# A change to a kernel

A Trainium2 kernel in Tile. Each change is traced through the code before it is run; then its result is given, and at the end why.

## The inputs

From the reference program:

~~~python
D_MODEL = 1024
BATCH = 1
SEQ = 512
DEPTH = 1
MIX_WIDTH = D_MODEL
GMLP_WIDTH = MIX_WIDTH // 2
RWKV_WIDTH = MIX_WIDTH - GMLP_WIDTH
HEAD_DIM = 64
GMLP_HEADS = GMLP_WIDTH // HEAD_DIM
RWKV_HEADS = RWKV_WIDTH // HEAD_DIM
CHUNK = 128
DECAY_LORA = 32
ICLR_LORA = 32
GATE_LORA = 96
RWKV_PROJ = 3 * RWKV_WIDTH + DECAY_LORA + ICLR_LORA + GATE_LORA
IN_WIDTH = 2 * GMLP_WIDTH + RWKV_PROJ
N_GROUPS = 4
EXPERTS_PER_GROUP = 8
N_EXPERTS = N_GROUPS * EXPERTS_PER_GROUP
TOP_K = 2
EXPERT_HIDDEN = 512
MOE_BLOCK = 128
RMS_EPS = 1e-6
LN_EPS = 1e-5
GN_EPS = 64e-5
DEPTH_2 = 2
PLE_DIM = 256
N_EVEN = (DEPTH_2 + 1) // 2
N_ODD = DEPTH_2 // 2
SSD_HEADS = 16
SSD_HEAD_DIM = 64
SSD_INNER = SSD_HEADS * SSD_HEAD_DIM
SSD_GROUPS = 2
SSD_HPG = SSD_HEADS // SSD_GROUPS
SSD_STATE = 128
SSD_CONV = 4
SSD_CHUNK = 128
SSD_XBC = SSD_INNER + 2 * SSD_GROUPS * SSD_STATE
SC_DIM = 1024
SC_CONV = 3
MIX_IN = SSD_INNER + SSD_XBC + SSD_HEADS + 3 * SC_DIM
MIX_OUT = SSD_INNER + SC_DIM
def setup_inputs(seed=0):
    out = dict(first_inputs(seed))
    for name, value in second_inputs(seed + 1).items():
        if name != "x":
            out[name + "_2"] = value
    return out
def setup_inputs(seed=0):
    import zlib
    import numpy as np
    out = dict(_drawn_inputs(seed))
    spreads = {}
    factors = {'ada_b': 4.974,
     'norm1_g': 3.462,
     'gmlp_ln_w': 7.621,
     'gmlp_ln_b': 29.05,
     'gmlp_bs': 3.46,
     'rwkv_w2': 6.962,
     'rwkv_a0': 2.727,
     'rwkv_k_k': 26.138,
     'rwkv_k_a': 5.449,
     'rwkv_gn_w': 27.071,
     'rwkv_gn_b': 46.335,
     'norm2_g': 3.524,
     'router_group_b': 8.0,
     'router_expert_b': 22.628,
     'ssd_conv_b_2': 8.0,
     'ssd_d_2': 4.399,
     'ssd_norm_w_2': 29.595,
     'b_qkv_2': 8.0,
     'attn_sinks_2': 8.0,
     'b_o_2': 5.052,
     'b_ple_gate_2': 8.0}
    for name, (base, spread) in spreads.items():
        noise = np.random.default_rng([zlib.crc32(name.encode()), seed]).standard_normal(out[name].shape)
        drawn = base * np.exp(spread * noise) if base else spread * noise
        out[name] = jnp.asarray(drawn.astype(out[name].dtype))
    for name, factor in factors.items():
        out[name] = (out[name] * factor).astype(out[name].dtype)
    return out
~~~

## The kernel

This version passes the check below. Parts that the changes do not touch are left out, as marked.

~~~python
import math
from contextlib import ExitStack
from itertools import zip_longest
import numpy as np
import concourse.bass as bass
import concourse.tile as tile
from concourse import mybir
F32 = mybir.dt.float32
F32R = mybir.dt.float32r
BF16 = mybir.dt.bfloat16
I32 = mybir.dt.int32
U32 = mybir.dt.uint32
AF = mybir.ActivationFunctionType
OP = mybir.AluOpType
AX = mybir.AxisListType
PSUM = bass.MemoryType.PSUM
T = 512
WT = 1024
D = 1024
DC = D // 128
E05 = math.exp(-0.5)
ALPHA = 4.0 ** 0.25
PV = {}
_pv_n = 0
def _pv(name, cols):
    global _pv_n
    PV[name] = (_pv_n, cols)
    _pv_n += cols
# ... lines 29 to 36 left out
NPV = _pv_n
_zr = 1024
WIN_GROUPS = [np.arange(_zr + 1536, _zr + 1664), np.arange(_zr + 1568, _zr + 1696)]
# ... lines 40 to 43 left out
WIN_HEAD = [((0, 1), range(4)), ((2, 3), range(4)), ((4,), range(8)), ((0, 1), range(4, 8)), ((2, 3), range(4, 8))]
WOUT_A = 6
def k_split(n, kk=8):
    return [min(WT // n, kk - k) for k in range(0, kk, WT // n)]
def pack_cols(w, groups):
    out = []
    for g in groups:
        k = 0
        for kt in k_split(len(g), w.shape[0] // 128):
            out.append(w[k * 128:(k + kt) * 128][:, g].reshape(kt, 128, len(g)).transpose(1, 0, 2).reshape(128, -1))
            k += kt
    return np.concatenate(out, axis=1)
CONST = {}
def _const_array(which):
    p = np.arange(128)[:, None]
    q = np.arange(128)[None, :]
    ph, q64 = p % 64, np.arange(64)[None, :]
    row = lambda v: np.broadcast_to(np.asarray(v, np.float32)[None, :], (128, len(v)))
    if which == "c0":
        parts = [("ident", (p == q)), ("ones", np.ones((128, 128))), ("su", (p <= q))]
# ... lines 64 to 74 left out
    elif which == "c2":
        parts = [
            ("before", (p < q)),
            ("io128", row(np.arange(128))),
            ("io16", row(np.arange(16))),
            ("io32", row(np.arange(32))),
            ("io4b", row(np.arange(4) - 4)),
            ("io8b", row(np.arange(8) - 8)),
            ("tok", np.arange(4)[None, :] * 128 + p),
        ]
# ... lines 85 to 92 left out
CONSTS = {n: _const_array(n) for n in ("c0", "c1", "c2", "c3")}
QPERM = np.concatenate([np.arange(64 * h, 64 * h + 64) for c_ in range(2) for i_ in range(4)
# ... lines 95 to 98 left out
    def pv(v):
        return np.asarray(v).reshape(-1, 128).T
# ... lines 101 to 148 left out
class Core:
    def __init__(self, tc, ctx, A):
        self.tc, self.nc, self.A, self.ctx = tc, tc.nc, A, ctx
        nc = self.nc
        pool = lambda **k: ctx.enter_context(tc.tile_pool(**k))
        self.cp = pool(name="cp", bufs=1)
        self.psx = None
        self.pvt = self.cp.tile([128, NPV], F32, name="pvt")
        nc.sync.dma_start(self.pvt, A["pv"])
        self.cst = {}
        self.const("c0", self.cp)
    def const(self, n, pool):
        self.cst[n] = pool.tile([128, CONSTS[n].shape[1]], F32, name="cst_" + n)
        self.nc.sync.dma_start(self.cst[n], self.A[n])
    def c(self, n):
        w, o, m = CONST[n]
        return self.cst[w][:, o:o + m]
    def pv(self, n, i=None):
        o, m = PV[n]
        return self.pvt[:, o:o + m] if i is None else self.pvt[:, o + i:o + i + 1]
    def open_x(self):
        self.xs = ExitStack()
        self.xp = self.xs.enter_context(self.tc.tile_pool(name="xp", bufs=1, side="right", reuse_waits="tile"))
        self.x = self.xp.tile([128, DC, T], F32, name="x")
    def close_x(self):
        self.xs.close()
    def banks(self, **n):
        if self.psx:
            self.psx.close()
        self.psx = ExitStack()
        self.ctx.push(self.psx)
        self.psp = {k: self.psx.enter_context(self.tc.tile_pool(name="ps_" + k, bufs=v, space=PSUM))
                    for k, v in n.items()}
    def weights(self, es, raw, hi, lo):
        self.raw, self.hip, self.lop = ([es.enter_context(self.tc.tile_pool(name=n, bufs=b, reuse_waits="tile"))]
                                        for n, b in (("raw", raw), ("hip", hi), ("lop", lo)))
    def mm(self):
        return self.psp["mm"].tile([128, T], F32, name="mm")
    def aux(self, tag="aux"):
        return self.psp[tag].tile([128, T], F32, name=tag)
    def wtile(self, pools, dt, name):
        return pools[0].tile([128, WT], dt, name=name)
    def load(self, src, kt, n):
        r = self.wtile(self.raw, F32, "raw")
        self.nc.sync.dma_start(r[:, :kt * n].rearrange("p (k n) -> p k n", k=kt), src)
        return r, kt, n
    def conv(self, r, kt, n):
        nc = self.nc
        m = kt * n
        hi, lo = self.wtile(self.hip, F32R, "whi"), self.wtile(self.lop, F32R, "wlo")
        nc.scalar.activation(hi[:, :m], r[:, :m], AF.Copy)
        nc.vector.tensor_tensor(lo[:, :m], r[:, :m], hi[:, :m], op=OP.subtract)
        return [(hi[:, i * n:(i + 1) * n], lo[:, i * n:(i + 1) * n]) for i in range(kt)]
    def prep(self, src, kt, n):
        return self.conv(*self.load(src, kt, n))
    def prep_cols(self, w, c0, n, k0=0, kn=None):
        kn = kn or w.shape[0] // 128
        per = WT // n
        out = []
        k = k0
        while k < k0 + kn:
            kt = min(per, k0 + kn - k)
            out += self.prep(w[k * 128:(k + kt) * 128, c0:c0 + n].rearrange("(k p) n -> p k n", p=128), kt, n)
            k += kt
        return out
    def mm3(self, ps, w, xh, xl, start, stop):
        nc = self.nc
        h, l = w
        nc.tensor.matmul(ps, h, xh, start=start, stop=False)
        nc.tensor.matmul(ps, h, xl, start=False, stop=False)
        nc.tensor.matmul(ps, l, xh, start=False, stop=stop)
    def split(self, src, xh, xl):
        self.nc.scalar.activation(xh, src, AF.Copy)
        self.nc.vector.tensor_tensor(xl, src, xh, op=OP.subtract)
    def linear(self, ws, x, evac, k_outer=False):
        n = ws[0][0].shape[1]
        nm = n // 128
        K = len(ws)
# ... lines 227 to 234 left out
        else:
            for m in range(nm):
# ... lines 237 to 239 left out
                evac(m, ps)
    def rsqrt(self, v, r0, tmp=None):
        nc = self.nc
        nc.scalar.activation(r0, v, AF.Abs_reciprocal_sqrt)
        if tmp is None:
            nc.vector.tensor_tensor(v, v, r0, op=OP.mult)
            nc.vector.scalar_tensor_tensor(v, v, -0.5, r0, op0=OP.mult, op1=OP.mult)
        else:
            nc.scalar.activation(tmp, r0, AF.Square)
            nc.vector.scalar_tensor_tensor(v, v, -0.5, tmp, op0=OP.mult, op1=OP.mult)
        nc.vector.scalar_tensor_tensor(r0, v, 1.5, r0, op0=OP.add, op1=OP.mult)
        return r0
class Weave:
    HOP = 0.15
    def __init__(self):
        self.now, self.done, self.tasks, self.beats, self.free = 0.0, set(), [], [], dict(v=0.0, a=0.0)
    def add(self, name, gen, after=(), pace=None, lead=0.0):
        self.tasks.append(dict(name=name, gen=gen, after=set(after), ready=None, pace=pace, lead=lead))
    def beat(self, gen, start, period):
        self.beats.append([start, period, gen])
    def then(self, ops):
        at = self.now
        for op in ops.split():
            at = max(at + self.HOP, self.free[op[0]]) + float(op[1:])
            self.free[op[0]] = at
        return at + self.HOP if ops else at
# ... lines 266 to 277 left out
                    t["ready"] = self.now
            t = min(can, key=lambda t: t["ready"] - (t["lead"] if t["ready"] <= self.now else 0.0))
            self.now = max(self.now, t["ready"])
            r = next(t["gen"], None)
            if r is None:
                self.tasks.remove(t)
                self.done.add(t["name"])
            elif isinstance(r, str):
                t["after"].add(r)
            else:
                self.now += r[0]
                t["ready"] = t["ready"] + t["pace"] if t["pace"] else self.then(r[1])
                if len(r) > 2:
                    self.then(r[2])
    def end(self):
        for b in self.beats:
            for _ in b[2] or ():
                pass
def rms(K, t, xs, out):
    nc, c = K.nc, K.c
    ss = K.aux()
    for k in range(DC):
        sq = t(k % 2)
        nc.scalar.activation(sq, xs[k], AF.Square)
        nc.tensor.matmul(ss, c("ones"), sq, start=(k == 0), stop=(k == DC - 1))
    v = t(2)
    nc.vector.tensor_scalar(v, ss, 1.0 / D, 1e-6, op0=OP.mult, op1=OP.add)
    r = K.rsqrt(v, t(3), t(0))
    for k in range(DC):
        nc.vector.tensor_tensor(out(k), xs[k], r, op=OP.mult)
def first(K, dbg):
    tc, nc, A = K.tc, K.nc, K.A
    K.banks(mm=2, aux=2, inv=1, ix=1, it=1, seq=1)
    es = ExitStack()
    K.weights(es, 3, 3, 3)
    pool = lambda **k: es.enter_context(tc.tile_pool(**k))
    act = pool(name="act", bufs=8)
    er = ExitStack()
    rw = er.enter_context(tc.tile_pool(name="rw", bufs=1))
    rw2 = er.enter_context(tc.tile_pool(name="rw2", bufs=3))
    rt_ = ExitStack()
    rt = rt_.enter_context(tc.tile_pool(name="rt", bufs=2))
    t = lambda n: rt.tile([128, T], F32, name="s_" + n, bufs=2)
    pvt = K.pvt
    K.const("c1", rw)
    c, pv = K.c, K.pv
    xin = []
    for h in range(2):
        for i in range(4):
            k = 4 * h + i
            xt = act.tile([128, T], F32, name="xl")
            nc.sync.dma_start(xt, A["xT"][128 * k:128 * k + 128, :])
            xin.append(xt)
    mod = K.cp.tile([128, 48], F32, name="mod")
    def ada_half(f):
        acc = rw.tile([128, 512], F32, name="acc")
        pr = K.aux("seq")
        for k in range(8):
            r1, r2 = t(("cs", "kk")[k % 2]), t(("sg", "a")[k % 2])
            for r, o in ((r1, 512 * f), (r2, 1024 + 512 * f)):
                nc.sync.dma_start(r, A["ada_w"][k * 128:(k + 1) * 128, o:o + 512])
            if k == 0:
                nc.vector.tensor_scalar(acc, r1, pv("c", 0), None, op0=OP.mult)
            else:
                nc.vector.scalar_tensor_tensor(acc, r1, pv("c", k), acc, op0=OP.mult, op1=OP.add)
            nc.tensor.matmul(pr[:1], pv("c", k), r2, start=(k == 0), stop=(k == 7))
            yield
        row = t("e1")
        nc.scalar.activation(row[:1], pr[:1], AF.Copy)
        pm = K.aux()
        for i in range(4):
            nc.tensor.matmul(pm[:, i:i + 1], acc[:, i * 128:(i + 1) * 128], c("ones")[:, :1], start=True, stop=True)
        for i in range(4):
            nc.tensor.matmul(pm[:, 4 + i:5 + i], row[:1, i * 128:(i + 1) * 128], c("ones")[:1, :1],
                             start=True, stop=True)
        nc.vector.tensor_tensor(mod[:, :16].rearrange("p (m f i) -> p m f i", m=2, f=2)[:, :, f],
                                pm[:, :8].rearrange("p (m i) -> p m i", m=2),
                                pv("ada_b")[:, :16].rearrange("p (m f i) -> p m f i", m=2, f=2)[:, :, f], op=OP.add)
    def ada_steps(c0, n):
        acc = rw.tile([128, n], F32, name="acc")
        for k in range(8):
            r, _, _ = K.load(A["ada_w"][k * 128:(k + 1) * 128, None, c0:c0 + n], 1, n)
            if k == 0:
                nc.vector.tensor_scalar(acc, r[:, :n], pv("c", 0), None, op0=OP.mult)
            else:
                nc.vector.scalar_tensor_tensor(acc, r[:, :n], pv("c", k), acc, op0=OP.mult, op1=OP.add)
            yield 0, 0
        ps = K.aux()
        m = n // 128
        for i in range(m):
            nc.tensor.matmul(ps[:, i:i + 1], acc[:, i * 128:(i + 1) * 128], c("ones")[:, :1], start=True, stop=True)
        o = c0 // 128
        nc.vector.tensor_tensor(mod[:, o:o + m], ps[:, :m], pv("ada_b")[:, o:o + m], op=OP.add)
    h = []
    def modulate(f):
        G = K.cp.tile([128, 4], F32, name=f"nG{f}")
        nc.vector.scalar_tensor_tensor(G, mod[:, 8 + 4 * f:12 + 4 * f], 1.0, pv("norm1_g")[:, 4 * f:4 * f + 4],
                                       op0=OP.add, op1=OP.mult)
        for i in range(4):
            k = 4 * f + i
            xn = nt_(k % 2)
            if k % 2:
                nc.scalar.activation(xn, xin[k], AF.Identity, scale=G[:, i:i + 1], bias=mod[:, k:k + 1])
            else:
                nc.vector.tensor_scalar(xn, xin[k], G[:, i:i + 1], mod[:, k:k + 1], op0=OP.mult, op1=OP.add)
            xh = act.tile([128, T], F32R, name="xh")
            xl = act.tile([128, T], F32R, name="xl")
            K.split(xn, xh, xl)
            h.append((xh, xl))
    nt_ = lambda i: t(("bt", "dm", "kt", "e1")[i])
    rms(K, nt_, xin, lambda k: xin[k])
    for _ in ada_half(0):
        pass
    off = [0]
    for g in WIN_GROUPS:
        off.append(off[-1] + len(g) * 8)
    def win_head(i):
        return K.prep(A["w_in"][:, i * WT:(i + 1) * WT].rearrange("p (k n) -> p k n", k=8), 8, 128)
    def win(g):
        n = len(WIN_GROUPS[g])
        ws, o = [], off[g]
        for kt in k_split(n):
            ws += K.prep(A["w_in"][:, o:o + kt * n].rearrange("p (k n) -> p k n", k=kt), kt, n)
            o += kt * n
        return ws
    def wout(m):
        if m < 8:
            o = m * WOUT_A * 128
            return K.prep(A["w_out_a"][:, o:o + WOUT_A * 128].rearrange("p (k n) -> p k n", k=WOUT_A), WOUT_A, 128)
        m -= 8
        return K.prep(A["w_out_b"][m * 128:(m + 1) * 128, None, :], 1, 1024)
# ... lines 409 to 411 left out
    AHEAD = 2
    def take():
        while todo and len(made) < AHEAD + 1:
            made.append(todo.pop(0)())
        return made.pop(0)
    omm = rw.tile([128, 14], F32, name="omm")
    o = PV["mu_l0"][0]
    nc.vector.tensor_scalar(omm, pvt[:, o:o + 14], -1.0, 1.0, op0=OP.mult, op1=OP.add)
    oka = rw.tile([128, 4], F32, name="oka")
    nc.vector.tensor_scalar(oka, pv("k_a"), -1.0, 1.0, op0=OP.mult, op1=OP.add)
    def shift(ps, out, name, i):
        col = PV[name][0] + i
        nc.scalar.activation(out, ps, AF.Copy, scale=omm[:, col - o:col - o + 1])
        nc.vector.scalar_tensor_tensor(out[:, 1:], ps[:, :T - 1], pvt[:, col:col + 1], out[:, 1:],
                                       op0=OP.mult, op1=OP.add)
    wa2 = rw.tile([64, 512], F32, name="wa2")
    nc.gpsimd.dma_start(wa2, A["wa2"])
    g2 = rw.tile([128, 512], F32, name="g2")
    nc.gpsimd.memset(g2[:32], 0.0)
    nc.gpsimd.dma_start(g2[32:], A["g2"])
    lx = rw.tile([128, T], F32, name="lx")
    lg = rw.tile([128, T], F32, name="lg")
    heads = [K.mm(), K.mm(), K.aux("inv"), K.aux("ix"), K.aux("it")]
    def head(ms, f, tiles):
        for i in range(4):
            for m in ms:
                w = tiles[m][i] if m < 4 else tiles[m][4 * f + i]
                K.mm3(heads[m], w, *h[4 * f + i], start=(f + i == 0), stop=(f + i == 4))
                yield
# ... lines 441 to 452 left out
    tiles = [t0[:4], t0[4:], t1[:4], t1[4:], tv]
# ... lines 454 to 459 left out
    Z = {}
    yT = {}
    keep = lambda n: rw2.tile([128, T], F32, name="q_" + n)
    for _ in head((2, 3, 4), 1, tiles):
        pass
    for m in range(3):
        Z[0, m] = rt.tile([128, T], F32, name="z_" + "rkv"[m])
        shift(heads[2 + m], Z[0, m], ("mu_r", "mu_k", "mu_v")[m], 0)
    def lin_pair(j):
        for m in range(3):
            ws = take()
            ps = K.mm()
            for k in range(8):
                K.mm3(ps, ws[k], *h[k], start=(k == 0), stop=(k == 7))
                if k < 7:
                    yield (0.64, "", "a0.95 v1.13") if k == 0 else (0.64, "")
            o = rt.tile([128, T], F32, name="z_" + "rkv"[m])
            shift(ps, o, ("mu_r", "mu_k", "mu_v")[m], j)
            Z[j, m] = o
            yield (0.64, "", "a0.57 v0.66") if m < 2 else (0.64, "a0.57 v0.66")
    c8 = lambda t: t.rearrange("p (c t) -> p c t", t=64)
    HS = (slice(0, 64), slice(64, 128))
    CC = [slice(i * 64, (i + 1) * 64) for i in range(8)]
    mb = lambda n, w=8: c(n)[:, None, :].to_broadcast([128, w, 64])
    ST = {}
    def prod(l, r, same=False, bank="aux"):
        ps = K.aux(bank)
        for cc in CC:
            for s in HS:
                nc.tensor.matmul(ps[s, cc], l[s, cc], r[s] if same else r[s, cc], start=True, stop=True)
        return ps
    def tok(src, o):
        ps = K.aux()
        for cc in CC:
            for s in HS:
                nc.tensor.matmul(ps[s, cc], src[s, cc], c("i64")[s], start=True, stop=True)
        nc.scalar.activation(o, ps, AF.Copy)
        return o
    def rwkv_a(j):
# ... lines 499 to 502 left out
        sg = t("sg")
        nc.scalar.activation(sg, ps, AF.Sigmoid, bias=pv("w0", j))
        yield 0.43, "", "a1.85"
        ps = K.aux()
        nc.tensor.matmul(ps, wa2[32:64, js], lx[32:64], start=True, stop=True)
        a = t("a")
        nc.scalar.activation(a, ps, AF.Sigmoid, bias=pv("a0", j))
        kk = t("kk")
        nc.vector.tensor_scalar(kk, k, pv("k_k", j), None, op0=OP.mult)
# ... lines 512 to 515 left out
        nc.vector.tensor_tensor_scan(cs, c("cstart"), sg, 0.0, op0=OP.mult, op1=OP.add)
        dm = t("dm")
        nc.vector.tensor_tensor(c8(dm), c8(cs), c8(cs)[:, :, 31:32].to_broadcast([128, 8, 64]), op=OP.subtract)
        fc = rw2.tile([128, 8], F32, name="q_fc")
        nc.vector.tensor_tensor(fc[:, :7, None], c8(dm)[:, :7, 63:64], c8(cs)[:, 1:, 31:32], op=OP.add)
        nc.vector.tensor_tensor(sg, dm, sg, op=OP.subtract)
        ps = K.aux()
        nc.tensor.matmul(ps, c("bd"), sq, start=True, stop=True)
        nc.vector.tensor_scalar(sq, ps, 1e-24, None, op0=OP.max)
        yield 0.85, "v0.6 v0.6 v0.1 v0.6 v0.6"
        bt = t("bt")
        ri = K.rsqrt(sq, t("e1"), bt)
        e1 = t("cs")
        nc.scalar.activation(e1, dm, AF.Exp, scale=-E05)
        nc.scalar.activation(dm, dm, AF.Exp, scale=E05)
        nc.scalar.activation(sg, sg, AF.Exp, scale=-E05)
        nc.scalar.activation(fc[:, :7], fc[:, :7], AF.Exp, scale=-E05)
        e1i, ep = dm, sg
        art = rw2.tile([128, 8, 2, 64], F32, name="q_art")
        nc.vector.tensor_tensor(kk, kk, ri, op=OP.mult)
        nc.vector.tensor_tensor(bt, kk, a, op=OP.mult)
        nc.vector.tensor_tensor(art[:, :, 1, :], c8(r), c8(e1), op=OP.mult)
        nc.vector.tensor_tensor(bt, bt, e1i, op=OP.mult)
        nc.vector.scalar_tensor_tensor(art[:, :, 0, :], c8(kk), -1.0, c8(ep), op0=OP.mult, op1=OP.mult)
# ... lines 540 to 542 left out
        nt = rw.tile([128, T], F32, name="s_nt", bufs=2)
# ... lines 544 to 558 left out
        ST[j] = dict(nt=nt)
        nc.scalar.activation(a, a, AF.Identity, scale=pv("k_a", j), bias=oka[:, j:j + 1])
        k2 = a
        nc.vector.tensor_tensor(k2, k, a, op=OP.mult)
# ... lines 563 to 568 left out
        yield 1.28, "a0.7 v0.6 v0.6", "v0.66 a0.5"
        ktt = tok(kt, t("dm"))
        yield 1.28, "", "a0.5"
        aak, ark = t("cs"), t("e1")
        yield from within(kt, aak, ark)
        ps = K.aux()
# ... lines 575 to 578 left out
        S = keep("S")
        nc.scalar.activation(S, prod(ktt, vt), AF.Copy)
        yield 1.28, "", "a0.5"
        U, y1 = keep("U"), rw2.tile([128, T], F32, name="q_y1", bufs=4)
# ... lines 583 to 587 left out
    def part(t, sz, w=None):
        n = t.shape[1]
        if w is None:
            return t.rearrange("p (c b s) -> p c b s", c=8, s=sz)
        if n == 64:
            return t.rearrange("p (b u s) -> p b u s", u=2, s=sz)[:, :, w, :]
        return t.rearrange("p (c b u s) -> p c b u s", c=8, u=2, s=sz)[:, :, :, w, :]
    def rwkv_inv(j):
        nt = ST[j]["nt"]
        X, XT = rw.tile([128, T], F32, name="s_X"), keep("XT")
# ... lines 598 to 603 left out
        def halves(l, r, sz, w, bank):
            ps = K.aux(bank)
            rh = part(r, sz, w)
            for ch in range(8):
                for s in HS:
                    nc.tensor.matmul(ps[s, ch * 32:(ch + 1) * 32], l[s, CC[ch]], rh[s, ch], start=True, stop=True)
            return part(ps[:, :256], sz)
        for sz in (2, 4, 8, 16, 32):
            P = rw.tile([128, T], F32, name="s_P")
# ... lines 613 to 652 left out
    def rwkv_out(j):
# ... lines 654 to 656 left out
        py = K.aux()
# ... lines 658 to 666 left out
        nc.vector.tensor_tensor(y, py, y, op=OP.add)
# ... lines 668 to 671 left out
        sq = rw.tile([128, T], F32, name="o_sq")
# ... lines 673 to 676 left out
        ri = K.rsqrt(sq, rw.tile([128, T], F32, name="o_ri"))
# ... lines 678 to 685 left out
    def gmlp_v(q):
        wv = take()
        for b in range(4):
# ... lines 689 to 698 left out
            if q == 0:
                vn.append(rw.tile([128, 512], F32, name="vn", bufs=4))
# ... lines 701 to 704 left out
            st = rw2.tile([128, 6], F32, name="gst")
            nc.vector.bn_stats(st, v)
            ag = rw2.tile([128, 2], F32, name="gag")
            nc.vector.bn_aggr(ag, st)
            sd = rw2.tile([128, 1], F32, name="gsd")
            nc.vector.tensor_scalar(sd, ag[:, 1:2], 1e-5, None, op0=OP.add)
            rs = K.rsqrt(sd, rw2.tile([128, 1], F32, name="grs"))
            nc.vector.tensor_scalar(v, v, ag[:, 0:1], rs, op0=OP.subtract, op1=OP.mult)
    gm = []
    def gmlp_u():
        lnr = [t("dm"), t("e1")]
        r_ = A["ln_rows"]
        for i in range(2):
# ... lines 718 to 732 left out
        for m in range(4):
# ... lines 734 to 741 left out
            for b in range(4):
                for s in range(2):
                    nc.tensor.matmul(pm[s * 64:(s + 1) * 64, b * 128:(b + 1) * 128],
                                     vn[b][:, (2 * m + s) * 64:(2 * m + s + 1) * 64],
                                     wsT[m // 2][:, (2 * (m % 2) + s) * 128:(2 * (m % 2) + s + 1) * 128],
                                     start=True, stop=True)
            g = t(("dm", "e1")[m // 2])
            nc.vector.tensor_tensor(g.rearrange("p (b t) -> p b t", b=4), pm.rearrange("p (b t) -> p b t", b=4),
                                    bst[:, None, m * 128:(m + 1) * 128].to_broadcast([128, 4, 128]), op=OP.add)
# ... lines 751 to 755 left out
    def fin(i, y):
        xh = act.tile([128, T], F32R, name="xh")
        xl = act.tile([128, T], F32R, name="xl")
        K.split(y, xh, xl)
        yT[i] = (xh, xl)
    def add_x(m, ps):
        nc.vector.scalar_tensor_tensor(K.x[:, m, :], ps, mod[:, 16 + m:17 + m], K.x[:, m, :], op0=OP.mult, op1=OP.add)
    def out_a():
        for m in range(8):
            ws = take()
            ps = K.mm()
            for k in range(WOUT_A):
                K.mm3(ps, ws[k], *yT[k], start=(k == 0), stop=(k == WOUT_A - 1))
                yield (0.64, "", "a0.95 v1.13") if k == 0 else (0.64, "")
            add_x(m, ps)
# ... lines 771 to 773 left out
        after = [DENSE[i - 1] for i in [DENSE.index(n)] if i] + dict(L2=["A0"], L3=["A1"], u=["A3"]).get(n, [])
# ... lines 775 to 785 left out
    K.open_x()
    for k in range(DC):
        nc.sync.dma_start(K.x[:, k, :], A["xT"][128 * k:128 * k + 128, :])
    w.run("O1")
# ... lines 790 to 797 left out
    K.banks(mm=4, aux=4)
    K.ss = K.aux()
    sqs = []
    def square():
        nc.tensor.matmul(K.ss, c("ones"), sqs[0], start=(len(done) == 0), stop=(len(done) == 7))
        done.append(sqs.pop(0))
    done = []
    for m in range(8):
# ... lines 806 to 812 left out
        sqs.append(rw.tile([128, T], F32, name="o_sq" if m % 2 else "o_ri"))
        nc.scalar.activation(sqs[-1], K.x[:, m, :], AF.Square)
    square()
    square()
    K.mod = mod
    er.close()
    if dbg:
        dbg(K, locals())
    es.close()
DENSE = ["L1", "L2", "v0", "L3", "v1", "u"]
LEAD = dict(A=2.0, I=0.0, Q=6.0, O=0.0)
PACE = dict(L1=2.0, L2=1.6, v0=2.0, L3=2.0, v1=1.6, u=1.4, out=0.8)
BIG = 1.0e6
SLOTS = 2 * T
BLK = 96
MORE = 10
def moe(K, dbg):
    tc, nc, A = K.tc, K.nc, K.A
    c, pv, mod = K.c, K.pv, K.mod
    ET = mybir.EngineType
    K.mid = K.ctx.enter_context(tc.tile_pool(name="mid", bufs=1))
    es = ExitStack()
    K.weights(es, 6, 7, 7)
    pool = lambda **k: es.enter_context(tc.tile_pool(reuse_waits="tile", **k))
    mo = pool(name="mo", bufs=1)
    mo2 = pool(name="mo2", bufs=2)
    xsort = mo.tile([128, DC, SLOTS + BLK], F32, name="xsort")
# ... lines 840 to 843 left out
    rwt = mo.tile([128, DC, 36], F32, name="rwt")
    nc.gpsimd.dma_start(rwt, A["rw"].rearrange("(k p) n -> p k n", p=128))
    rbt = mo.tile([128, 1], F32, name="rbt")
    nc.gpsimd.dma_start(rbt[:36], A["rb"])
    one16, bef16 = mo.tile([128, 128], BF16, name="one16"), mo.tile([128, 128], BF16, name="bef16")
# ... lines 849 to 851 left out
    def weights(name, e):
        src = A["moe_" + name][e]
        if len(src.shape) == 3:
            src = src.rearrange("o k n -> (o k) n")
        src = src.rearrange("(p k) n -> p k n", p=128)
        kt = WT // src.shape[2]
        hs = []
        for k in range(0, src.shape[1], kt):
            hs += K.prep(src[:, k:k + kt, :], kt, src.shape[2])
        return hs
    raw0 = [K.load(gate0[:, k:k + 2, :], 2, 512) for k in range(0, 8, 2)]
    er = ExitStack()
    rt = er.enter_context(tc.tile_pool(name="rt", bufs=1, reuse_waits="tile"))
    h2 = rt.tile([128, DC, T], F32, name="h2")
    ps_l = K.mm()
    v = rt.tile([128, T], F32, name="n0")
    nc.vector.tensor_scalar(v, K.ss, 1.0 / D, 1e-6, op0=OP.mult, op1=OP.add)
    r = K.rsqrt(v, rt.tile([128, T], F32, name="n1"), rt.tile([128, T], F32, name="n2"))
    G = mo.tile([128, DC], F32, name="nG")
    nc.vector.scalar_tensor_tensor(G, mod[:, 32:40], 1.0, pv("norm2_g"), op0=OP.add, op1=OP.mult)
    for k in range(DC):
        hk = h2[:, k, :]
        nc.vector.scalar_tensor_tensor(hk, K.x[:, k, :], G[:, k:k + 1], r, op0=OP.mult, op1=OP.mult)
        nc.scalar.activation(hk, hk, AF.Identity, bias=mod[:, 24 + k:25 + k])
        nc.tensor.matmul(ps_l[:36], rwt[:, k, :], hk, start=(k == 0), stop=(k == DC - 1))
    LT = rt.tile([36, T], F32, name="LT")
    nc.scalar.activation(LT, ps_l[:36], AF.Identity, bias=rbt[:36])
    ps_l = K.mm()
    for b in range(4):
        nc.tensor.transpose(ps_l[:, b * 36:(b + 1) * 36], LT[:, b * 128:(b + 1) * 128], c("ident")[:36, :36])
    L = rt.tile([128, 4, 36], F32, name="L")
    nc.vector.tensor_copy(L.rearrange("p b n -> p (b n)"), ps_l[:, :144])
    for b in range(4):
        ht = rt.tile([128, D], F32, name="ht", bufs=2)
# ... lines 886 to 892 left out
    def sm(shape, dt=F32, p=None):
        n[0] += 1
        return (p or rt).tile([128] + shape, dt, name=f"r{n[0]}")
    V = nc.vector
    io = lambda name, m: c(name)[:, None, :].to_broadcast([128, 4, m])
    bc = lambda a, m: a[:, :, None].to_broadcast([128, 4, m])
    def first_max(x, m, iob):
        mx, eq, mn, oh = sm([4]), sm([4, m]), sm([4]), sm([4, m])
        V.tensor_reduce(mx, x, axis=AX.X, op=OP.max)
        V.tensor_tensor(eq, x, bc(mx, m), op=OP.is_equal)
        V.tensor_tensor(eq, eq, io(iob, m), op=OP.mult)
        V.tensor_reduce(mn, eq, axis=AX.X, op=OP.min)
        V.tensor_tensor(oh, io(iob, m), bc(mn, m), op=OP.is_equal)
        return mx, oh
# ... lines 907 to 909 left out
    ge, gs, gp = sm([4, 4]), sm([4]), sm([4])
    V.tensor_tensor(ge, gl, bc(gm, 4), op=OP.subtract)
    nc.scalar.activation(ge, ge, AF.Exp)
    V.tensor_reduce(gs, ge, axis=AX.X, op=OP.add)
# ... lines 914 to 921 left out
    e2, den, wt = sm([4]), sm([4]), sm([2, 4])
    V.tensor_tensor(e2, m2, m1, op=OP.subtract)
    nc.scalar.activation(e2, e2, AF.Exp)
    V.tensor_scalar(den, e2, 1.0, None, op0=OP.add)
# ... lines 926 to 929 left out
    E = [E2[:, 0], E2[:, 1]]
# ... lines 931 to 946 left out
    V.tensor_tensor_scan(st, cnt, zero32, 0.0, op0=OP.add, op1=OP.add)
    V.tensor_tensor(st, st, cnt, op=OP.subtract)
    sti = sm([32], I32, p=mo)
    V.tensor_copy(sti, st)
# ... lines 951 to 963 left out
    for i in range(2):
        B = sm([4, 8])
        V.tensor_tensor(B, c("io16")[:, None, :8].to_broadcast([128, 4, 8]), bc(pbf[:, i, :], 8), op=OP.is_equal)
        V.tensor_tensor(B, B, bc(c("tok"), 8), op=OP.mult)
        for b in range(4):
            R = rt.tile([128, 128], F32, name="R", bufs=3)
# ... lines 970 to 982 left out
    for i in range(2):
        for b in range(4):
            R = rt.tile([128, 128], F32, name="R", bufs=3)
            V.tensor_scalar(R[:, :BLK], c("io128")[:, :BLK], rank[:, i, b:b + 1], None, op0=OP.is_equal)
            B = rt.tile([128, 64], F32, name="B2", bufs=3)
# ... lines 988 to 990 left out
    def rows_of(ps, m, mk):
        f, yi, w = mk("f", [m]), mk("yi", [m], I32), mk("w", [m])
        f, yi, w, ps = f[:BLK], yi[:BLK], w[:BLK], ps[:BLK]
        V.tensor_scalar(f, ps[:, :m], 0.5, BIG, op0=OP.is_lt, op1=OP.mult)
        V.tensor_tensor(f, f, ps[:, :m], op=OP.add)
        V.tensor_scalar(yi, f, -1.0, None, op0=OP.add)
        V.tensor_copy(w, ps[:, m:2 * m])
        return yi, w
# ... lines 999 to 1002 left out
    x0 = [mo.tile([128, DC, BLK], F32R, name=n_) for n_ in ("x0h", "x0l")]
    for s in range(8):
# ... lines 1005 to 1008 left out
        for q in range(2):
# ... lines 1010 to 1014 left out
            if s == 0:
                K.split(ps[:, :, :BLK], x0[0][:, 4 * q:4 * q + 4, :], x0[1][:, 4 * q:4 * q + 4, :])
            (nc.scalar.copy if q else V.tensor_copy)(o, ps)
    K.ple = tc.dram_tile([2, D, T], F32, name="ple")
    for i in range(2):
        p = rt.tile([128, 2, T], F32, name="p")
        nc.sync.dma_start(p, A["pT"][i].rearrange("(k p) t -> p k t", p=128))
        ph, pl = rt.tile([128, 2, T], F32R, name="ph"), rt.tile([128, 2, T], F32R, name="pl")
        K.split(p, ph, pl)
        wp = [K.prep(A["w_ple"][i][k * 128:(k + 1) * 128, None, :], 1, D)[0] for k in range(2)]
        for m in range(8):
# ... lines 1026 to 1029 left out
            o = rt.tile([128, T], F32, name="po", bufs=2)
# ... lines 1031 to 1036 left out
    V.tensor_tensor_scan(qe, nx, zero32, 0.0, op0=OP.add, op1=OP.add)
    V.tensor_tensor(qs, qe, nx, op=OP.subtract)
    nxi = sm([1], I32, p=mo)
    V.tensor_copy(nxi, qe[:, 31:32])
# ... lines 1041 to 1043 left out
    E = E32
    er.close()
    wk = pool(name="wk", bufs=2)
    def lin(ps, xh, xl, ww, n0=0):
        for k in range(len(ww)):
            wh, wl = ww[k]
            wh, wl = wh[:, n0:n0 + 512], wl[:, n0:n0 + 512]
            nc.tensor.matmul(ps, xh[:, k, :], wh, start=(k == 0), stop=False)
            nc.tensor.matmul(ps, xl[:, k, :], wh, start=False, stop=False)
            nc.tensor.matmul(ps, xh[:, k, :], wl, start=False, stop=(k == len(ww) - 1))
    def gated(e, start, wg=None):
        if start is None:
            xh, xl = x0
        else:
            xh = wk.tile([128, DC, BLK], F32R, name="exh")
            xl = wk.tile([128, DC, BLK], F32R, name="exl")
            K.split(xsort[:, :, bass.ds(start, BLK)], xh, xl)
        pg, pu = K.mm()[:BLK], K.mm()[:BLK]
        lin(pg, xh, xl, wg or weights("gate", e))
        g = wk.tile([BLK, 512], F32, name="eg")
# ... lines 1064 to 1067 left out
    def turned(g):
        gv = g.rearrange("p (f k) -> p k f", k=4)
        pt = K.aux()
        for k in range(4):
            nc.tensor.transpose(pt[:, k * BLK:(k + 1) * BLK], gv[:, k, :], c("ident")[:BLK, :BLK])
        hh = wk.tile([128, 4, BLK], F32R, name="ehh")
        hl = wk.tile([128, 4, BLK], F32R, name="ehl")
        K.split(pt[:, :4 * BLK].rearrange("p (k t) -> p k t", k=4), hh, hl)
        return hh, hl
    def down(e, hh, hl, yi, w):
        wd = weights("down", e)
        y = wk.tile([BLK, D], F32, name="ey")
        for q in range(2):
            pd = K.aux()[:BLK]
            lin(pd, hh, hl, wd, q * 512)
            nc.scalar.activation(y[:, q * 512:(q + 1) * 512], pd, AF.Copy, scale=w)
        nc.gpsimd.indirect_dma_start(out=yd, out_offset=bass.IndirectOffsetOnAxis(ap=yi, axis=0),
                                     in_=y, in_offset=None, bounds_check=2 * T - 1, oob_is_err=False)
    def overflow(total):
        eo = ExitStack()
        ov = eo.enter_context(tc.tile_pool(name="ov", bufs=1))
        om = lambda n, shape, dt=F32: ov.tile([128] + shape, dt, name="o_" + n)
# ... lines 1090 to 1096 left out
        V.tensor_tensor(lt_, q3, b3(qs), op=OP.is_ge)
        V.tensor_tensor(ge, lt_, ge, op=OP.subtract)
        V.tensor_tensor(t8, q3, b3(qs), op=OP.subtract)
        V.tensor_scalar(t8, t8, 1.0, float(BLK), op0=OP.add, op1=OP.mult)
        V.tensor_tensor(t8, t8, b3(st), op=OP.add)
# ... lines 1102 to 1120 left out
        for i in range(2):
            for b in range(4):
                R, B = om("R", [BLK]), om("B", [32])
# ... lines 1124 to 1164 left out
    K.r = K.xp.tile([128, T], F32, name="r3")
    for b in range(4):
# ... lines 1167 to 1169 left out
        for q in range(2):
# ... lines 1171 to 1174 left out
            for i in range(4):
                k = 4 * q + i
                V.scalar_tensor_tensor(K.x[:, k, bs], ps[:, i * 128:(i + 1) * 128], mod[:, 40 + k:41 + k],
                                       K.x[:, k, bs], op0=OP.mult, op1=OP.add)
            sq = wk.tile([128, 4, 128], F32, name="eg")
# ... lines 1180 to 1182 left out
        v = wk.tile([128, 128], F32, name="cv")
        V.tensor_scalar(v, ss[:, bs], 1.0 / D, 1e-6, op0=OP.mult, op1=OP.add)
        K.rsqrt(v, K.r[:, bs])
    es.close()
HALVES = (slice(0, T // 2), slice(T // 2, T))
class LayerNorm:
    def __init__(self, K, t):
        self.K, self.t = K, t
        self.s, self.q = t("s"), t("q")
        self.n = [0, 0]
    def add(self, x, half=None):
# ... lines 1194 to 1206 left out
    def finish(self, half):
        K, nc = self.K, self.K.nc
# ... lines 1209 to 1212 left out
        m, v = self.s[:, sl], self.q[:, sl]
        nc.scalar.activation(m, p1[:, sl], AF.Copy, scale=1.0 / D)
        sq = self.t("sq")[:, sl]
        nc.scalar.activation(sq, p1[:, sl], AF.Square, scale=1.0 / D)
        nc.vector.scalar_tensor_tensor(v, p2[:, sl], 1.0 / D, sq, op0=OP.mult, op1=OP.subtract)
        nc.vector.tensor_scalar(v, v, 0.0, 1e-5, op0=OP.max, op1=OP.add)
        self.m, self.r = m, K.rsqrt(v, self.t("r")[:, sl], sq)
    def apply(self, x, half, g, b, xh, xl):
        nc = self.K.nc
        sl = HALVES[half]
        x, xh, xl = x[:, sl], xh[:, sl], xl[:, sl]
        nc.vector.tensor_tensor(x, x, self.m, op=OP.subtract)
        nc.vector.tensor_tensor(x, x, self.r, op=OP.mult)
        nc.vector.tensor_scalar(x, x, g, b, op0=OP.mult, op1=OP.add)
        self.K.split(x, xh, xl)
def second(K, out, dbg=None):
    tc, nc, A = K.tc, K.nc, K.A
# ... lines 1230 to 1232 left out
    rows = K.mid.tile([128, 304], F32, name="rows2")
    r_ = A["rows2"]
    nc.gpsimd.dma_start(rows, bass.AP(tensor=r_.tensor, offset=r_.offset, ap=[[0, 128], [1, 304]]))
    dtb, alog, snk, bv = rows[:, 0:16], rows[:, 16:32], rows[:, 32:48], rows[:, 48:304]
    chunks = lambda: [K.x[:, k, :] for k in range(DC)]
    act = es.enter_context(tc.tile_pool(name="act", bufs=16, reuse_waits="tile"))
    pair = lambda: (act.tile([128, T], F32R, name="xh"), act.tile([128, T], F32R, name="xl"))
    eb = ExitStack()
    fp = eb.enter_context(tc.tile_pool(name="fn", bufs=1, reuse_waits="tile"))
    xs_ = chunks()
    x3 = []
    for k in range(DC):
        V.scalar_tensor_tensor(xs_[k], xs_[k], pv("final_g", k), K.r, op0=OP.mult, op1=OP.mult)
        xh, xl = pair()
        K.split(xs_[k], xh, xl)
        x3.append((xh, xl))
    xd = tc.dram_tile([D, T], F32, name="xd")
    for k in range(DC):
        nc.scalar.dma_start(xd[k * 128:(k + 1) * 128, :], xs_[k])
    eb.close()
    K.close_x()
    eb = ExitStack()
    sp = eb.enter_context(tc.tile_pool(name="ssd", bufs=1, reuse_waits="tile"))
    sp2 = eb.enter_context(tc.tile_pool(name="ssd2", bufs=2, reuse_waits="tile"))
    t1 = lambda n, m=T: sp.tile([128, m], F32, name="s_" + n)
    t2 = lambda n, m=T: sp2.tile([128, m], F32, name="s2_" + n)
    def group(c0, n=256):
        return K.prep_cols(A["w_mix"], c0, n)
    xf, Bf, Cf = [None] * 8, [None] * 2, [None] * 2
    def ev_conv(m):
        def ev(i, ps):
            j = m + i
            o = sp.tile([128, T], F32, name=f"s_xbc{j}")
            tmp = t2("cv")
            nc.scalar.activation(tmp, ps, AF.Identity, scale=pv("conv3", j), bias=pv("conv_b", j))
            for d in (1, 2, 3):
                V.scalar_tensor_tensor(tmp[:, d:], ps[:, :T - d], pv(f"conv{3 - d}", j), tmp[:, d:],
# ... lines 1270 to 1282 left out
    wdh, wdl = sp.tile([128, 128], F32R, name="wdh"), sp.tile([128, 128], F32R, name="wdl")
    K.split(wdr, wdh, wdl)
    ps = K.mm()
    for k in range(DC):
        ks = slice(k * 16, k * 16 + 16)
        K.mm3(ps[:16], (wdh[:, ks], wdl[:, ks]), *x3[k], start=(k == 0), stop=(k == DC - 1))
    dtT = t1("ar")
    nc.scalar.activation(dtT[:16], ps[:16], AF.Copy)
# ... lines 1291 to 1293 left out
    u = sp.tile([128, 4, 16], F32, name="d_u")
    V.tensor_tensor(u, ps[:, :64].rearrange("p (b h) -> p b h", b=4), dtb[:, None, :].to_broadcast([128, 4, 16]), op=OP.add)
    sm = lambda n: sp.tile([128, 4, 16], F32, name="d_" + n)
    fl = lambda t: t.rearrange("p b h -> p (b h)")
    y, z, w = sm("y"), sm("z"), sm("w")
    nc.scalar.activation(y, u, AF.Abs)
    nc.scalar.activation(y, y, AF.Exp, scale=-1.0)
    V.tensor_scalar(z, y, 2.0, None, op0=OP.add)
    V.reciprocal(z, z)
# ... lines 1303 to 1322 left out
    dec, dtd = sm("dec"), sm("dtd")
    V.tensor_tensor(fl(dtd), ps[:, :64], fl(acs), op=OP.subtract)
    nc.scalar.activation(fl(dec), ps[:, :64], AF.Exp)
    nc.scalar.activation(dtd, dtd, AF.Exp)
# ... lines 1327 to 1336 left out
    def short(i0):
        wb, wc, wh = (group(2560 + o + i0 * 128) for o in (0, 1024, 2048))
        for i in range(2):
# ... lines 1340 to 1347 left out
            o = t1("so")
            nc.scalar.activation(o, a, AF.Copy, scale=pv("sc2", j))
            for d in (1, 2):
                V.scalar_tensor_tensor(o[:, d:], a[:, :T - d], pv(f"sc{2 - d}", j), o[:, d:], op0=OP.mult, op1=OP.add)
# ... lines 1352 to 1357 left out
    def ssd(b, g):
# ... lines 1359 to 1371 left out
        row = sp.tile([128, 8, 128], F32, name="s2_row")
        nc.scalar.dma_start(row, bass.AP(tensor=ard.tensor, offset=ard.offset + (b * 16 + g * 8) * 128,
                                         ap=[[0, 128], [128, 8], [1, 128]]))
        M = sp.tile([128, 8, 128], F32, name="s2_M")
# ... lines 1376 to 1383 left out
        py = K.aux()
# ... lines 1385 to 1415 left out
        def ev(i, ps, m0):
            m = m0 + i
            sg = t2("cv")
            nc.scalar.activation(sg, ps, AF.Silu)
            V.tensor_tensor(xf[m], xf[m], sg, op=OP.mult)
            sq = t2("cv")
            nc.scalar.activation(sq, xf[m], AF.Square)
            if "a" not in acc:
                acc["a"] = t1("v")
                V.tensor_copy(acc["a"], sq)
            else:
                V.tensor_tensor(acc["a"], acc["a"], sq, op=OP.add)
# ... lines 1428 to 1443 left out
    lp = es.enter_context(tc.tile_pool(name="lp", bufs=1, reuse_waits="tile"))
    lp2 = es.enter_context(tc.tile_pool(name="lp2", bufs=2, reuse_waits="tile"))
    lt = lambda n: lp.tile([128, T], F32, name="l_" + n)
    lt2 = lambda n: lp2.tile([128, T], F32, name="l2_" + n)
    def cols(ws, m):
        return [(a[:, m * 128:(m + 1) * 128], b[:, m * 128:(m + 1) * 128]) for a, b in ws]
    def residual(ws, ys, m0, ln=None, scale=ALPHA, bias=None, k_outer=False):
        K.linear(ws, ys, lambda i, ps: add_to(m0 + i, ps, None, ln, scale, bias), k_outer)
    def add_to(m, ps, half, ln, scale, bias):
        sl = slice(0, T) if half is None else HALVES[half]
        x, ps = K.x[:, m, sl], ps[:, sl]
        if bias is not None:
            nc.scalar.activation(x, x, AF.Identity, scale=scale, bias=pv(bias, m))
            V.tensor_tensor(x, x, ps, op=OP.add)
        elif scale == 1.0:
            V.tensor_tensor(x, x, ps, op=OP.add)
        else:
            V.scalar_tensor_tensor(x, x, scale, ps, op0=OP.mult, op1=OP.add)
        if ln:
            ln.add(K.x[:, m, :], half)
    def residual_norm(wss, ys, m0, ln, g, b, i, scale=ALPHA, bias=None):
        ws = [cols(w, j) for w in wss for j in range(2)]
        xs = [pair() for _ in range(DC)]
# ... lines 1467 to 1475 left out
        return xs
    def linear_halves(ws, xs):
        ps = [K.mm() for _ in ws]
        for hs in HALVES:
            for k in range(DC):
                for p, w in zip(ps, ws):
                    K.mm3(p[:, hs], w[k], xs[k][0][:, hs], xs[k][1][:, hs], start=(k == 0), stop=(k == DC - 1))
        return ps
    def ffn_ple(i, xs, last):
        wg, wu, wd = A["w_ffn_gate"][i], A["w_ffn_up"][i], A["w_ffn_down"][i]
        ln = LayerNorm(K, lt)
# ... lines 1487 to 1491 left out
                def ev(j, ps):
                    pp[j] = ps
                def fin(j):
                    sg, h = lt2("sg"), lt2("h")
                    nc.scalar.activation(sg, pp["g", j], AF.Silu)
                    V.tensor_tensor(h, sg, pp["u", j], op=OP.mult)
                    hid.append(pair())
                    K.split(h, *hid[-1])
# ... lines 1500 to 1514 left out
        xs = residual_norm([down(2), down(3)], hid, 4, ln, "lnf_g", "lnf_b", i, scale=1.0)
# ... lines 1516 to 1539 left out
    xs = residual_norm([wo(3)], ysc + ysd, 6, ln, "lnm_g", "lnm_b", 0)
    xs = ffn_ple(0, xs, False)
    eq = ExitStack()
    ap = eq.enter_context(tc.tile_pool(name="at", bufs=1, reuse_waits="tile"))
    ap2 = eq.enter_context(tc.tile_pool(name="at2", bufs=2, reuse_waits="tile"))
    K.const("c3", ap)
    K.banks(mm=2, sc=2, pt=2, po=2)
    q = ap.tile([128, DC, T], F32, name="q")
    kk = ap.tile([128, 2, T], F32, name="kk")
    vv = ap.tile([128, 4, 256], F32, name="vv")
# ... lines 1550 to 1563 left out
    def attend(kc, b):
# ... lines 1565 to 1569 left out
        for s in range(2):
            hs = slice(s * 64, s * 64 + 64)
            for i0 in (0, 2):
# ... lines 1573 to 1577 left out
                P = lt2("sg").rearrange("p (i n) -> p i n", i=2)
                m = ap2.tile([128, 2], F32, name="pm")
# ... lines 1580 to 1583 left out
                nm, es_, sm_ = (ap2.tile([128, 2], F32, name=n_) for n_ in ("pn", "pe", "ps"))
# ... lines 1585 to 1599 left out
                PT = lt2("h")
# ... lines 1601 to 1612 left out
    def queries(kc):
        for g in range(2):
            m0 = kc * 4 + 2 * g
            K.linear(K.prep_cols(A["w_qkv"], m0 * 128, 256), xs,
                     lambda m, ps: nc.scalar.activation(q[:, m0 + m, :], ps, AF.Identity, bias=pv("b_q", m0 + m)))
    os_ = []
    def attended(kc):
        for b in range(4):
            attend(kc, b)
        for m in range(4 * kc, 4 * kc + 4):
            os_.append(pair())
            K.split(q[:, m, :], *os_[-1])
# ... lines 1625 to 1630 left out
    K.banks(mm=4, aux=4)
    ln = LayerNorm(K, lt)
    xs = residual_norm([K.prep_cols(A["w_o"], cg * 256, 256, 4, 4) for cg in range(4)], os_[4:], 0, ln,
                       "lnm_g", "lnm_b", 1, scale=1.0)
# ... lines 1635 to 1638 left out
def model(tc, A, out):
    with ExitStack() as ctx:
        K = Core(tc, ctx, A)
        first(K, None)
        moe(K, None)
        second(K, out)
def kernel(**inputs):
# ... lines 1646 to 1649 left out
    for name, a in lay_out(inputs).items():
        arrays[f"in_{name}_dram"] = a
        A[name] = nc.dram_tensor(f"in_{name}_dram", a.shape, mybir.dt.from_np(a.dtype), kind="ExternalInput").ap()
    out = nc.dram_tensor("out_0_dram", (D, T), F32, kind="ExternalOutput").ap()
# ... lines 1654 to 1658 left out
~~~

## The check

Each version is built for the chip and then run in the instruction-level simulator with its race detector on. The run must end, and the outputs must be finite and agree with the reference within bounds. A version can fail by a data race, a semaphore race, a deadlock, NaN or inf, wrong values, a read of memory that it has not written, or a refusal by the build. The simulator fills memory that was never written with NaN and refuses most reads of bytes that still belong to an earlier tile. Tile gives a tile its slot at its first write; tiles of one tag take their slots in the order in which the code first writes them, while other ready work may be reordered; a deadlock over slots is found when the kernel is built.

## Change 1, to the kernel above

~~~diff
--- before.py
+++ after.py
@@ -293,7 +293,7 @@
         for b in self.beats:
             for _ in b[2] or ():
                 pass
-def rms(K, t, xs, out):
+def rms(K, t, xs):
     nc, c = K.nc, K.c
     ss = K.aux()
     for k in range(DC):
@@ -302,9 +302,7 @@
         nc.tensor.matmul(ss, c("ones"), sq, start=(k == 0), stop=(k == DC - 1))
     v = t(2)
     nc.vector.tensor_scalar(v, ss, 1.0 / D, 1e-6, op0=OP.mult, op1=OP.add)
-    r = K.rsqrt(v, t(3), t(0))
-    for k in range(DC):
-        nc.vector.tensor_tensor(out(k), xs[k], r, op=OP.mult)
+    return K.rsqrt(v, t(3), t(0))
 def first(K, dbg):
     tc, nc, A = K.tc, K.nc, K.A
     K.banks(mm=2, aux=2, inv=1, ix=1, it=1, seq=1)
@@ -342,7 +340,7 @@
                 nc.vector.scalar_tensor_tensor(acc, r1, pv("c", k), acc, op0=OP.mult, op1=OP.add)
             nc.tensor.matmul(pr[:1], pv("c", k), r2, start=(k == 0), stop=(k == 7))
             yield
-        row = t("e1")
+        row = t("dm")
         nc.scalar.activation(row[:1], pr[:1], AF.Copy)
         pm = K.aux()
         for i in range(4):
@@ -375,17 +373,15 @@
                                        op0=OP.add, op1=OP.mult)
         for i in range(4):
             k = 4 * f + i
-            xn = nt_(k % 2)
-            if k % 2:
-                nc.scalar.activation(xn, xin[k], AF.Identity, scale=G[:, i:i + 1], bias=mod[:, k:k + 1])
-            else:
-                nc.vector.tensor_scalar(xn, xin[k], G[:, i:i + 1], mod[:, k:k + 1], op0=OP.mult, op1=OP.add)
+            x, sk = xin[k], mod[:, k:k + 1]
+            nc.vector.scalar_tensor_tensor(x, x, G[:, i:i + 1], rinv, op0=OP.mult, op1=OP.mult)
             xh = act.tile([128, T], F32R, name="xh")
             xl = act.tile([128, T], F32R, name="xl")
-            K.split(xn, xh, xl)
+            nc.scalar.activation(xh, x, AF.Identity, bias=sk)
+            nc.vector.scalar_tensor_tensor(xl, x, sk, xh, op0=OP.add, op1=OP.subtract)
             h.append((xh, xl))
     nt_ = lambda i: t(("bt", "dm", "kt", "e1")[i])
-    rms(K, nt_, xin, lambda k: xin[k])
+    rinv = rms(K, nt_, xin)
     for _ in ada_half(0):
         pass
     off = [0]
~~~

### Trace

**Step 1. The hunks.**
- Hunk 1: `rms` loses its `out` argument; signature only.
- Hunk 2: `rms` returns the `rsqrt` result (tag `s_e1`, pool `rt`, bufs 2); the eight in-place multiplies of `xin[k]` go.
- Hunk 3: `row` in `ada_half` moves from tag `s_e1` to `s_dm`.
- Hunk 4, first part: `modulate` drops the `xn` temporaries (`s_bt`, `s_dm`), scales `xin[k]` in place by `G` and `rinv`, and writes `xh` and `xl` (pool `act`, bufs 8) straight from `xin[k]` with the shift `mod[:, k:k + 1]`.
- Hunk 4, second part: the call becomes `rinv = rms(K, nt_, xin)`.

No PSUM tile, shape or hand-written semaphore is touched.

**Step 2. The arithmetic.** Before: xn = (x·r)·G + shift, hi = round(xn), lo = xn − hi. After: x becomes (x·G)·rinv, `xh` = round(x + sk), `xl` = (x + sk) − xh. The products differ only in rounding order. `G[:, i]` and `mod[:, k]` keep their indices: f=1, i=3 gives k=7, scale column 15, shift column 7. The values agree, if the instructions can run.

**Step 3. Other readers of `xin`.** Does anything printed expect the normalised `xin`? Only `modulate` reads it after `rms`; the residual `K.x` is loaded afresh from `A["xT"]`. The in-place write follows the ScalarE `Square` read of the same tile, a write-after-read edge that Tile tracks. The removed multiplies carried the wait on `r`; the new multiply reads `rinv` itself and inherits that wait.

**Step 4. Lifetime of `rinv`.** `rsqrt(v, t(3), t(0))` writes `r0`, the `s_e1` tile, fully and returns it. It now lives until the last multiply of `modulate(1)`. With `row` moved away, the next printed `s_e1` tile is `t("e1")` in `rwkv_a`, which takes the second slot. That tile depends on `Z`, hence on all of `h`, hence on `modulate(1)` having finished with `rinv`. No cycle arises on this tag in the printed lines.

**Step 5. `row` on `s_dm`.** First writes in order: `sq` for k=1, 3, 5, 7 in `rms`, then `row` of half 0, then `row` of half 1. Each `sq` is freed by its `ss` matmul, each `row` by the four matmuls `pm[:, 4 + i:5 + i]`. Only `row[:1]` is written and only `row[:1]` is read. Two slots suffice, and no reader waits on a later tile of the tag.

**Step 6. Operand legality.** The multiply has two SBUF tensors and an SBUF pointer scalar, all [128, ·] from partition 0, so start partitions match. The activation writes F32R with a [128,1] bias; the last instruction reads F32 `x`, pointer `sk` and F32R `xh`, and writes F32R. The Trainium skill does not say whether these opcodes have a separate float32r rule, so a refusal on that ground stays an open, minor risk.

**Step 7. The tag `xl` in pool `act`.** The loader writes `xt = act.tile([128, T], F32, name="xl")` eight times, into `act = pool(name="act", bufs=8)`. `modulate` allocates `xl = act.tile([128, T], F32R, name="xl")`. Same pool and same name give the same tag: eight slots of 2 KiB per partition. After the eight DMAs, `xin[0..7]` hold all eight. A slot is freed only when every accessor of its tile has finished.

**Step 8. How the passing version lived with that.** At k=0, `xn = nt_(0)` is written from `xin[0]`; that was the last read of `xin[0]`. Its slot is released, and `K.split(xn, xh, xl)` then writes `xl` from `xn` and `xh`, neither of which is under tag `xl`. Each trip frees one slot before it needs one: 8 live, 7, 8 again. The copy through `xn` was the step that decoupled release from allocation, and it is the step the change removes.

**Step 9. The new loop, trip k=0.** The multiply rewrites `xin[0]` in place. The activation writes `xh`, under tag `xh`, first of eight empty slots. Then comes `nc.vector.scalar_tensor_tensor(xl, x, sk, xh, op0=OP.add, op1=OP.subtract)`. This is the first write of the ninth tile of tag `xl`, so it needs a slot. It is also the last read of `xin[0]`, so that slot cannot be released until the instruction has run.

**Step 10. Can another slot come free first?** Eight tiles hold the eight slots, since `rinv` needs the squares of all eight `xin` and the multiply needs `rinv`; none can be loaded late.
- `xin[1]`: its last read is the write of `xl` for k=1, itself needing a slot, and ordered after the k=0 write within the tag.
- `xin[4]` (middle, `modulate(1)`, i=0): last read is the write of `xl` for k=4, in the same position.
- `xin[7]`: last read is the write of `xl` for k=7.

Every release of an `xin[k]` hangs on an instruction that needs a free `xl` slot, and none exists. Reordering the multiplies and activations changes nothing, since they are not last readers. Live tiles needed at k=0: 9 against 8.

**Step 11. The left-out lines.** The calls of `modulate(0)` and `modulate(1)` are not printed. `head` and `lin_pair` index `h[0..7]`, and the only printed `h.append` on this list is in `modulate`, so both calls take place. Whatever their placement, the count of step 10 holds. The later `xl` tiles in `fin` only queue behind the blocked ones.

**Step 12. Remaining places.** SBUF use does not grow: no new tag, no larger tile. PSUM: `ss` in `aux` is read by the same `tensor_scalar`, and `pm` and `pr` are unchanged. On VectorE the multiply and the `xl` write are neighbours through `x`, a read-after-write that Tile guards; on ScalarE the activation waits on the multiply. Both `mod[:, k]` columns for half f are written by the last line of `ada_half(f)`, the same columns the earlier code read.

**Step 13. Weighing.** Values, `rinv`'s lifetime and the move of `row` close. One fault is certain on every schedule: the first `xl` write in `modulate` needs a ninth slot of a tag with eight, and each of the eight holders is released only by such a write. A deadlock over slots is found at build, before any simulation, so no race, NaN or wrong value can be met earlier. The float32r operand question of step 6 is only possible and ranks below. The forecast is a slot deadlock reported when the kernel is built.

Verdict before the run: it deadlocks (chance of passing: 4 in 100).

### Result

The version deadlocked.

~~~text
DeadlockException: Deadlock detected!
Tile xl_259 (needed by I-261, InstTensorScalarPtr from kernel.py::381) is waiting for a slot of tag 'xl' (without tag= or offset=, a tile's tag is its name) of pool 'act' (bufs=8); all of that tag's slots are held by xl_103, xl_105, xl_107, xl_109, xl_111, xl_113, xl_115, xl_117.
Tile whi_251 (needed by I-253, InstActivation from kernel.py::199) is waiting for a slot of tag 'whi' (without tag= or offset=, a tile's tag is its name) of pool 'hip' (bufs=3); all of that tag's slots are held by whi_233, whi_239, whi_245.
Tile raw_411 (needed by I-412, InstDMACopy from kernel.py::193) is waiting for a slot of tag 'raw' (without tag= or offset=, a tile's tag is its name) of pool 'raw' (bufs=3); all of that tag's slots are held by raw_249, raw_387, raw_405.
If the tiles on a line above must be live at the same time, raise bufs= for their tag or give some of them another tag.
  line 1650, in kernel: with tile.TileContext(nc) as tc:
~~~

## Trying a fix

Steps 9 and 10 found it: `xl_259` is the ninth tile, `xl_103` to `xl_117` are the eight `xin` loads, and line 381 holds the `xl` write. The in-place multiply set it off; its product must go to a temporary, which costs no slot.

~~~diff
--- before.py
+++ after.py
@@ -374,6 +374,6 @@
         for i in range(4):
             k = 4 * f + i
-            x, sk = xin[k], mod[:, k:k + 1]
-            nc.vector.scalar_tensor_tensor(x, x, G[:, i:i + 1], rinv, op0=OP.mult, op1=OP.mult)
+            x, sk = nt_(k % 2), mod[:, k:k + 1]
+            nc.vector.scalar_tensor_tensor(x, xin[k], G[:, i:i + 1], rinv, op0=OP.mult, op1=OP.mult)
             xh = act.tile([128, T], F32R, name="xh")
             xl = act.tile([128, T], F32R, name="xl")
~~~

The multiply becomes the last reader of `xin[k]`, so its `xl` slot is free before the `xl` write needs one. The temporaries reuse `s_bt` and `s_dm`, two slots each, so no space is added. `row` now shares `s_dm` with odd `k`, but every holder is released by work that needs no later tile of that tag. What stays open is the left-out order of the `modulate` calls and the float32r operand; both look minor. Chance of passing: 91 in 100.

The patched version passed the check.

The run confirms that the cycle on tag `xl` is gone and that no second fault hid behind it; it was not run on a chip. The patch cures the fault. It gives up the in-place product, while the folded scaling stays. "must go to a temporary, which costs no slot" is too strong: a tag of its own for the `xin` loads would also break the cycle, if SBUF had room for its eight slots, and the temporary takes an `s_bt` or `s_dm` slot.

## Why change 1 failed

The rule comes from Tile's slot allocation: a tile takes its slot at its first write, and a slot returns only after every accessor of its tile has run. An instruction that first writes a tile therefore cannot be the one that frees the slot for it. The passing kernel had the same shared tag; the scaling into `xn = nt_(k % 2)` protected it, because that instruction was the last read of `xin[k]`.

On a chip. The build stops while the instructions are being ordered, so no program exists and nothing reaches a chip.

The trace in hindsight. Steps 7, 9 and 10 decided the case and hold. Step 11 rested on left-out calls of `modulate`; the waiting `xl` tile confirms that the loop is reached. Step 4 rested on printed lines only; the patched version keeps `rinv` on `s_e1` and passes, so no cycle arises there. The float32r doubt of step 6 is settled for the build and the simulator: the patched version keeps both instructions that write `xh` and `xl`. The trace did not foresee the waits on `whi` and `raw`, which likely follow from the first, since the `mm3` matmuls that release the weight tiles read `h`.

To carry over. When a Tile change removes a temporary, check whether an instruction now reads a tile and first writes another of the same pool and tag. Count the live tiles of that tag at that instruction against `bufs`.
